# A change to a kernel

A Trainium2 kernel in Tile for eight cores. Each change is traced through the code before it is run; then its result is given, and at the end why.

## The inputs

From the reference program:

~~~python
D_MODEL = 1024
BATCH = 1
SEQ = 256
DEPTH = 2
CHUNK = 64
HEAD_DIM = 64
EPS = 1e-6
ATTN_HEADS = 8
ATTN_WIDTH = ATTN_HEADS * HEAD_DIM
LEFT_CHUNKS = 8
BAND_CHUNKS = LEFT_CHUNKS + 1
BAND_LEN = BAND_CHUNKS * CHUNK
MAX_REL = 128
REL_TABLE = MAX_REL + CHUNK
SSM_WIDTH = D_MODEL // 4
SSM_GROUP = 16
SSM_GROUPS = SSM_WIDTH // SSM_GROUP
SSM_STATE = 64
DT_MIN = 1e-3
DT_MAX = 1e-1
RET_HEADS = 4
RET_WIDTH = RET_HEADS * HEAD_DIM
ROPE_BASE = 10000.0
MIX_WIDTH = ATTN_WIDTH + SSM_WIDTH + RET_WIDTH
IN_WIDTH = 3 * ATTN_WIDTH + SSM_WIDTH + 4 * RET_WIDTH
N_GROUPS = 4
EXPERTS_PER_GROUP = 8
N_EXPERTS = N_GROUPS * EXPERTS_PER_GROUP
TOP_K = 2
EXPERT_FF = 256
kernel_name = "hybrid_streaming_encoder_hmoe"
~~~

The reference program's inputs, by name, type and shape, before any split over the cores:

~~~text
x: bfloat16 [1, 256, 1024]
c: bfloat16 [1, 1024]
norm1_g: bfloat16 [2, 1024]
norm2_g: bfloat16 [2, 1024]
w_ada: bfloat16 [2, 1024, 6144]
b_ada: bfloat16 [2, 6144]
w_in: bfloat16 [2, 1024, 2816]
attn_rel_bias: bfloat16 [2, 8, 192]
ssm_a_re: bfloat16 [2, 16, 64]
ssm_a_im: bfloat16 [2, 16, 64]
ssm_log_dt: bfloat16 [2, 16]
ssm_b_re: bfloat16 [2, 16, 64, 16]
ssm_b_im: bfloat16 [2, 16, 64, 16]
ssm_c_re: bfloat16 [2, 16, 16, 64]
ssm_c_im: bfloat16 [2, 16, 16, 64]
ssm_d: bfloat16 [2, 256]
ssm_w_glu: bfloat16 [2, 256, 256]
ssm_b_glu: bfloat16 [2, 256]
ret_gn_g: bfloat16 [2, 256]
w_out: bfloat16 [2, 1024, 1024]
moe_w_group: bfloat16 [2, 1024, 4]
moe_b_group: bfloat16 [2, 4]
moe_w_expert: bfloat16 [2, 1024, 32]
moe_b_expert: bfloat16 [2, 32]
moe_w_gate: bfloat16 [2, 32, 1024, 256]
moe_w_up: bfloat16 [2, 32, 1024, 256]
moe_w_down: bfloat16 [2, 32, 256, 1024]
final_g: bfloat16 [1024]
~~~

## The kernel

This version passes the check below. Parts that the changes do not touch are left out, as marked.

~~~python
import math
import numpy as np
import ml_dtypes
import concourse.bass as bass
from concourse import mybir
BF = mybir.dt.bfloat16
F32 = mybir.dt.float32
I32 = mybir.dt.int32
E = mybir.EngineType
A = mybir.ActivationFunctionType
O = mybir.AluOpType
X = mybir.AxisListType.X
# ... lines 13 to 15 left out
MAGIC = 12582912.0
C1 = 6.28125
C2 = 2.0 * math.pi - C1
# ... lines 19 to 38 left out
def _tables():
    bf = ml_dtypes.bfloat16
    ident = np.eye(128, dtype=np.float32)
    anti = ident[::-1].copy()
    ones = np.full((128, 128), 1.0 / 1024.0, np.float32)
# ... lines 44 to 67 left out
    lg = np.log1p(-np.exp2(-5.0 - np.arange(4)))
    dec = np.zeros((4, 128, 384), np.float32)
    for h in range(4):
        for j in range(128):
            for n in range(384):
                i, jj = (n, j) if n < 256 else (n - 128, j + 128)
                if i >= jj:
                    dec[h, j, n] = math.exp(lg[h] * (i - jj)) / 8.0
    return cst, sel.reshape(4, 512).astype(bf), dec.astype(bf)
def kernel(tc, ins, outs):
# ... lines 78 to 85 left out
    V, S, G, PE, SP = nc.vector, nc.scalar, nc.gpsimd, nc.tensor, nc.sync
    sync = mybir.DependencyInfo(mybir.DependencyClass.Sync, mybir.DependencyReason.DATA)
    def tt(o, a, b, op, e=None):
        return (e or V).tensor_tensor(out=o, in0=a, in1=b, op=op)
    def ts(o, a, s1, op0, s2=None, op1=None, e=None):
        kw = {} if op1 is None else dict(op1=op1)
        return (e or V).tensor_scalar(out=o, in0=a, scalar1=s1, scalar2=s2, op0=op0, **kw)
    def stt(o, a, s, b, op0, op1):
        return V.scalar_tensor_tensor(out=o, in0=a, scalar=s, in1=b, op0=op0, op1=op1)
# ... lines 95 to 99 left out
    ):
        def ps(dt=F32, name="ps"):
            return pm.tile([128, 512 if dt == F32 else 1024], dt, name=name, tag="ps")
# ... lines 103 to 106 left out
        h2k = [[kp.tile([128, 2, 512], BF, name=f"h2k{l}{j}") for j in range(2)] for l in range(2)]
        msk = [kp.tile([128, 2, 4], BF, name=f"msk{l}") for l in range(2)]
        cwk = [kp.tile([128, 2, 4], BF, name=f"cwk{l}") for l in range(2)]
        mrv = [[kp.tile([128, 8, 64], BF, name=f"mrv{l}{j}") for j in range(4)] for l in range(2)]
        hT1 = [[kp.tile([128, 4, 256], BF, name=f"hT1_{l}{j}") for j in range(2)] for l in range(2)]
        fin = [kp.tile([128, 2, 256], BF, name=f"fin{j}") for j in range(4)]
        shared = [t[:] for t in modp + yta + yts + ytr + sum(h2k, []) + msk + cwk + sum(mrv, []) + hT1[0] + hT1[1] + fin]
        with tc.collective(replica_groups=RG, shared_outs=shared, sems=len(shared)) as cc:
            nsem = [0]
            def xchg(dst, src, **kw):
                sem = cc.sems[nsem[0]]
                nsem[0] += 1
                inc = cc.remote_dma_broadcast_einops(dst, src, remote_sem=sem, **kw)
                cc.wait_inc(sem, inc, acquire=[dst])
            paced = []
            WINDOW = 4
            def pload(o, i):
                d = SP.dma_start(out=o, in_=i)
                if len(paced) >= WINDOW:
                    tc.add_manual_dep(d.ins, paced[-WINDOW].ins.name, sync, reason="pace")
                paced.append(d)
                return d
            ccol = kp.tile([128, 1], BF, name="ccol")
            SP.dma_start(out=ccol[:], in_=ins["c"][:, :].rearrange("o p -> p o"))
            wada = kp.tile([128, 6144], BF, name="wada", tag="wada")
            SP.dma_start(out=wada[:, 0:2048], in_=ins["w_ada"][0, :, 0:2048])
            xown = kp.tile([32, 1024], BF, name="xown")
            cst = kp.tile([128, 2304], BF, name="cst")
            SP.dma_start(out=cst[:, 0:256], in_=cst_d[:, 0:256])
            SP.dma_start(out=xown[:], in_=ins["x"][0, bass.ds(pid * 32, 32), :])
            rb = kp.tile([2, 192], BF, name="rb")
            bgl = kp.tile([1, 2, 256], BF, name="bgl")
            are = kp.tile([128, 2], BF, name="are")
            aim = kp.tile([128, 2], BF, name="aim")
            ldt = kp.tile([128, 2], BF, name="ldt")
            for g in range(2):
                G.dma_start(out=ldt[g * 64:(g + 1) * 64, :],
                            in_=bass.AP(ins["ssm_log_dt"][:, :].tensor, g, [[0, 64], [2, 2]]))
            G.dma_start(out=are[:], in_=ins["ssm_a_re"][:, :, :].rearrange("l g p -> (g p) l"))
            G.dma_start(out=aim[:], in_=ins["ssm_a_im"][:, :, :].rearrange("l g p -> (g p) l"))
# ... lines 147 to 152 stand in the diff
            onesrow = kp.tile([1, 32], BF, name="onesrow")
            V.memset(onesrow[:], 1.0)
            bbs = [kp.tile([128, 2, 32], BF, name=f"bb{l}") for l in range(2)]
            for l in range(2):
                V.memset(bbs[l][:], 0.0)
            cb = kp.tile([32, 2, 2, 128], BF, name="cb")
            V.memset(cb[:], 0.0)
            ident, ones = cst[:, 0:128], cst[:, 128:256]
# ... lines 161 to 180 left out
            plain = lambda o, i: SP.dma_start(out=o, in_=i)
            load_win(0, plain, range(2))
            rowsA = kp.tile([96, 128], BF, name="rowsA")
            SP.dma_start(out=rowsA[:], in_=ins["b_ada"][:, :].rearrange("l (j p) -> (l j) p", p=128))
            rowsB = kp.tile([40, 128], BF, name="rowsB")
            SP.dma_start(out=rowsB[0:16, :], in_=ins["norm1_g"][:, :].rearrange("l (j p) -> (l j) p", p=128))
            SP.dma_start(out=rowsB[16:32, :], in_=ins["norm2_g"][:, :].rearrange("l (j p) -> (l j) p", p=128))
            SP.dma_start(out=rowsB[32:40, :], in_=ins["final_g"][:].rearrange("(j p) -> j p", p=128))
            SP.dma_start(out=rb[:], in_=ins["attn_rel_bias"][:, :, :].rearrange("l h n -> (l h) n"))
# ... lines 190 to 193 left out
            dec = kp.tile([128, 384], BF, name="dec")
            gng = kp.tile([128, 2, 32], BF, name="gng")
            gnh = kp.tile([128, 2, 32], F32, name="gnh")
            mod = kp.tile([128, 96], F32, name="mod")
            bada = kp.tile([128, 96], F32, name="bada")
            gvec = kp.tile([128, 40], F32, name="gvec")
            scal = kp.tile([128, 4, 8], F32, name="scal")
# ... lines 201 to 206 stand in the diff
                    PE.matmul(p[:, j:j + 1], lhsT=w[:, (c0 % 48 + j) * 128:(c0 % 48 + j + 1) * 128],
                              rhs=cond[:], start=True, stop=True)
                m = kp.tile([128, n], F32, name=f"mods{i}")
                def go():
                    last = V.tensor_copy(m[:], p[:, 0:n])
                    xchg(modp[i][:], m[:], repeat="R p f -> S p R f")
                    return last
# ... lines 214 to 229 stand in the diff
                    S.activation(out=sq[:, 4 * j:4 * j + 4], in_=xT[:, 4 * j:4 * j + 4], func=A.Square)
                    for k in range(4 * j, 4 * j + 4):
                        PE.matmul(p[:, 0:32], lhsT=ones, rhs=sq[:, k, :], start=(k == 0), stop=(k == 7))
                if pre is not None:
                    pre()
                if nwarm:
                    warm(nwarm)
                m = wk.tile([128, 32], F32, name="nms")
                S.activation(out=m[:], in_=p[:, 0:32], func=A.Sqrt, bias=epst[:])
                xs = wk.tile([128, 8, 32], F32, name="nxs")
                r = wk.tile([128, 32], F32, name="nrs")
                rb_ = r[:].unsqueeze(1).to_broadcast([128, 4, 32])
                if r_first:
                    V.reciprocal(out=r[:], in_=m[:])
                    for j in range(2):
                        q = slice(4 * j, 4 * j + 4)
                        mark["x"] = tt(xs[:, q], xT[:, q], rb_, O.mult)
                    V.tensor_copy(rbx[:, 0:127], rb[:, 0:1].to_broadcast([2, 127]))
                    V.tensor_copy(rbx[:, 127:319], rb[:])
                    V.tensor_copy(rbx[:, 319:512], rb[:, 191:192].to_broadcast([2, 193]))
                    SP.dma_start(out=scr[:, :], in_=rbx[:])
                s, sh = scale_shift()
                sb = [s[:, 4 * j:4 * j + 4].unsqueeze(2).to_broadcast([128, 4, 32]) for j in range(2)]
                if not r_first:
                    for j in range(2):
                        q = slice(4 * j, 4 * j + 4)
                        tt(xs[:, q], xT[:, q], sb[j], O.mult)
                    mark["r"] = V.reciprocal(out=r[:], in_=m[:])
                if reload is not None:
                    S.activation(out=dmy[0:1, 1:2], in_=m[0:1, 0:1], func=reload, scale=0.0)
                qs = [slice(4 * j, 4 * j + 4) for j in range(2)]
                xr = [wk.tile([128, 4, 32], F32, name=f"nxr{j}") for j in range(2)]
# ... lines 262 to 277 stand in the diff
                    if l == 0:
                        mod_recv(0, 0, 16)
                    else:
                        mod_recv(2, 48, 16)
                    return make_scale(l, 0)
                h1b = [kp.tile([128, 4, 32], BF, name=f"h1b{l}{j}") for j in range(2)]
                last = norm(xT, ss, [t[:] for t in h1b], nwarm=(20 if l == 0 else 16), r_first=(l == 0), reload=reload, pre=pre)
                for j in range(2):
                    xchg(hT1[l][j][:], h1b[j][:], repeat="R p k t -> S p k (R t)")
                return last
            cosT, ssA, ssB = [], [], []
            def ssm_tables(l, extra=()):
                c2 = kp.tile([128, 512], BF, name=f"cosT{l}")
                s2 = kp.tile([128, 512], BF, name=f"sinA{l}")
                s3 = kp.tile([128, 512], BF, name=f"sinB{l}")
                jobs = [(o, s_, None) for o, s_ in extra] + [(c2[:, 0:256], 0.25, l), (s2[:, 0:256], 0.0, l)]
                fs, ks = [], []
                for i, (o, s_, l_) in enumerate(jobs):
                    n = 2 if l_ is None else 256
                    f = wk.tile([128, n], F32, name=f"scf{n}{i % 2}", tag=f"scf{n}{i % 2}")
                    if l_ is None:
                        ts(f[:], fr[:], s_, O.add)
                    else:
                        ts(f[:], trow, fr[:, l:l + 1], O.mult, s_, O.add)
                    fs.append(f)
                for i, (o, s_, l_) in enumerate(jobs):
                    n = 2 if l_ is None else 256
                    k_ = wk.tile([128, n], F32, name=f"sck{n}{i % 2}", tag=f"sck{n}{i % 2}")
                    ts(k_[:], fs[i][:], MAGIC, O.add, MAGIC, O.subtract)
                    ks.append(k_)
                for f, k_ in zip(fs, ks):
                    tt(f[:], f[:], k_[:], O.subtract)
                for f, (o, s_, l_) in zip(fs, jobs):
                    S.activation(out=o, in_=f[:], func=A.Sin, scale=TWO_PI)
                cosT.append(c2)
                ssA.append(s2)
                ssB.append(s3)
                def fin():
                    G.tensor_copy(c2[:, 256:512], c2[:, 0:256])
                    ts(s2[:, 256:512], s2[:, 0:256], -1.0, O.mult, e=G)
                    G.tensor_copy(s3[:, 0:256], s2[:, 0:256])
                    G.tensor_copy(s3[:, 256:512], s2[:, 0:256])
                return fin
            def ssm_weights(l):
# ... lines 322 to 324 left out
                ts(t1[:], br[:, l], wr[:, l:l + 1], O.mult)
                ts(t2[:], br[:, l], wi[:, l:l + 1], O.mult)
                for g in range(2):
                    q = slice(g * 64, (g + 1) * 64)
                    tt(bb[q, 0, g * 16:(g + 1) * 16], t1[q, 0, :], t2[q, 1, :], O.subtract)
                    tt(bb[q, 1, g * 16:(g + 1) * 16], t1[q, 1, :], t2[q, 0, :], O.add)
            def ssm_weights_t(l):
# ... lines 332 to 334 left out
                for j in range(2):
                    PE.transpose(p[0:32, j * 128:(j + 1) * 128], bb[:, j, :], ident)
# ... lines 337 to 339 left out
                for j in range(2):
                    PE.transpose(p[:, j * 32:(j + 1) * 32], cb[:, l, j, :], ident[0:32, 0:32])
                V.tensor_copy(cT[:, 0, :], p[:, 0:32])
                ts(cT[:, 1, :], p[:, 0:32], -1.0, O.mult)
                ts(cT[:, 2, :], p[:, 32:64], -1.0, O.mult)
                dg = kp.tile([32, 32], BF, name=f"dg{l}")
                ts(dg[:], ident[0:32, 0:32], dd[:, l:l + 1], O.mult)
                return bT, cT, dg
            def attn_bias(l):
# ... lines 349 to 351 left out
                b = kp.tile([128, 512], BF, name=f"bias{l}")
                tt(b[:], p[:], mask, O.add)
                return b
            S.activation(out=dmy[0:1, 0:1], in_=dmy[0:1, 1:2], func=A.Tanh)
            th = kp.tile([128, 1], F32, name="cth")
            S.activation(out=th[:], in_=ccol[:], func=A.Tanh, scale=0.5)
            cf = kp.tile([128, 1], F32, name="cf")
            ts(cf[:], ccol[:], 0.5, O.mult)
            stt(cond[:], th[:], 1.0, cf[:], O.add, O.mult)
            lamr, lami, dt = small("lamr"), small("lami"), small("dt")
# ... lines 362 to 372 stand in the diff
                    d = SP.dma_start(out=o, in_=i)
                    tc.add_manual_dep(d.ins, x.ins.name, sync, reason="behind the exchange")
                return ld
            load_win(0, behind(last), range(2, 5))
            SP.dma_start(out=cst[:, 256:512], in_=cst_d[:, 256:512])
            for j, nm in enumerate(("re", "im")):
                SP.dma_start(out=br[:, :, j, :], in_=ins["ssm_b_" + nm][:, :, :, :].rearrange("l g p c -> (g p) l c"))
            for j, nm in enumerate(("re", "im")):
                for g in range(2):
                    SP.dma_start(out=cb[g * 16:(g + 1) * 16, :, j, g * 64:(g + 1) * 64],
                                in_=ins["ssm_c_" + nm][:, g].rearrange("l c p -> c l p"))
            xT = kp.tile([128, 8, 32], F32, name="xT0")
            p = ps(BF)
            for k in range(8):
                PE.transpose(p[:, k * 32:(k + 1) * 32], xown[:, k * 128:(k + 1) * 128], ident[0:32, 0:32])
            V.tensor_copy(xT[:], p[:, 0:256].rearrange("p (k t) -> p k t", k=8))
            def rows_in():
# ... lines 390 to 408 stand in the diff
            SP.dma_start(out=hk[:], in_=bass.AP(scr[0:2, 0:384].tensor, 0, [[1, 128], [512, 2], [1, 384]]))
            SP.dma_start(out=dd[:], in_=ins["ssm_d"][:, :].rearrange("l p -> p l"))
            SP.dma_start(out=gng[:], in_=bass.AP(ins["ret_gn_g"][:, :].tensor, 0, [[0, 128], [32, 2], [1, 32]]))
            SP.dma_start(out=cst[:, 1152:1792], in_=cst_d[:, 1152:1792])
            SP.dma_start(out=dec[:], in_=dec_d[bass.ds(pid // 2, 1), :, :].rearrange("a p f -> p (a f)"))
            SP.dma_start(out=bgl[:], in_=ins["ssm_b_glu"][:, :].unsqueeze(0))
            SP.dma_start(out=cst[:, 1792:2304], in_=cst_d[:, 1792:2304])
            sn, cs = small("sn"), small("cs")
            ssm_tables(0, [(sn[:], 0.0), (cs[:], 0.25)])()
            S.activation(out=dmy[0:1, 3:4], in_=cs[0:1, 0:1], func=A.Exp, scale=0.0)
            G.tensor_scalar(out=gnh[:], in0=gng[:], scalar1=0.5, scalar2=None, op0=O.mult)
            tt(nr[:], rr[:], cs[:], O.mult)
            tt(ni[:], rr[:], sn[:], O.mult)
            ts(nr[:], nr[:], -1.0, O.add)
            t1_, t2_, t3_ = small("t1_"), small("t2_"), small("t3_")
            tt(t1_[:], ni[:], lami[:], O.mult)
            tt(wr[:], nr[:], lamr[:], O.mult)
            tt(t2_[:], ni[:], lamr[:], O.mult)
            tt(t3_[:], nr[:], lami[:], O.mult)
            tt(wr[:], wr[:], t1_[:], O.add)
            tt(wi[:], t2_[:], t3_[:], O.subtract)
            tt(wr[:], wr[:], den[:], O.mult)
            tt(wi[:], wi[:], den[:], O.mult)
            ssmw, bias = [], []
            wrt = kp.tile([128, 2, 8, 36], BF, name="wrt")
            rbb = kp.tile([1, 2, 36], BF, name="rbb")
            def load_router(l):
                pload(wrt[:, l, :, 0:4], ins["moe_w_group"][l].rearrange("(k p) f -> p k f", p=128))
                pload(wrt[:, l, :, 4:36], ins["moe_w_expert"][l].rearrange("(k p) f -> p k f", p=128))
            def load_wada(l, c0, n, after=None):
                for c in range(c0, c0 + n, 1024):
                    d = pload(wada[:, c:c + 1024], ins["w_ada"][l, :, c:c + 1024])
                    if after is not None:
# ... lines 442 to 453 left out
            def load_moe(l, after=None):
                ws = []
                for e in range(4):
# ... lines 457 to 460 left out
                    for k in (0, 4):
                        d = pload(gu[:, k:k + 4, 0, :], g_[:, k:k + 4, :])
                        if after is not None:
# ... lines 464 to 467 left out
                    ws.append((gu, d_))
# ... lines 469 to 472 left out
            SP.dma_start(out=rbb[:, :, 0:4], in_=ins["moe_b_group"][:, :].unsqueeze(0))
            SP.dma_start(out=rbb[:, :, 4:36], in_=ins["moe_b_expert"][:, :].unsqueeze(0))
            moew = load_moe(0)
            def mixers(l, hT, w, send):
# ... lines 477 to 492 left out
                if l == 0:
                    ssmw.append(ssm_weights_t(0))
                proj(pu, 32, 416, 4)
                if l == 0:
                    bias.append(attn_bias(0))
                bT, cT, dg = ssmw[l]
                u_ = wk.tile([32, 256], BF, name="u_")
                S.copy(out=u_[:], in_=pu[0:32, 0:256])
# ... lines 501 to 512 left out
                S.activation(out=q_[:], in_=pqk[0:64, 0:256], func=A.Copy, scale=0.125)
                b_ = wk.tile([128, 512], BF, name="b_", tag="b_")
                S.copy(out=b_[:], in_=pb[:])
                qr = wk.tile([64, 256], BF, name="qr")
                kr = wk.tile([64, 256], BF, name="kr")
                V.tensor_copy(k_[:], pqk[64:128, 0:256])
                tt(qr[:], r0[0:64, :], r1[0:64, :], O.add)
                tt(kr[:], r0[64:128, :], r1[64:128, :], O.add)
                ptm = ps(name="ptm")
                ptm3 = ptm[:].rearrange("p (i f) -> p i f", i=2)
                def token_major(i):
                    for k in range(8):
# ... lines 525 to 538 stand in the diff
                x0 = wk.tile([128, 512], BF, name="x0", tag="x0")
                x1 = wk.tile([128, 512], BF, name="x1", tag="x1")
                pz = ps(name="pzz")
                tt(z1[:, 256:512], b_[:, 0:256], ssA[l][:, 256:512], O.mult, e=G)
                tt(z0[:], b_[:], cosT[l][:], O.mult)
                tt(z1[:, 0:256], b_[:, 256:512], ssA[l][:, 0:256], O.mult)
                PE.matmul(pz[:, 0:256], lhsT=ident, rhs=z0[:, 0:256], start=True, stop=False)
                PE.matmul(pz[:, 256:512], lhsT=ident, rhs=z0[:, 256:512], start=False, stop=False)
                PE.matmul(pz[:, 0:256], lhsT=ident, rhs=z1[:, 0:256], start=False, stop=False)
                PE.matmul(pz[:, 256:512], lhsT=ident, rhs=z1[:, 256:512], start=False, stop=True)
                token_major(1)
                def scan(j):
                    c = slice(j * 256, (j + 1) * 256)
# ... lines 552 to 569 stand in the diff
                gg = wk.tile([128, 2, 32], F32, name="gg")
                tt(gg[:], vv[:, :, 128:160], gnh[:, l:l + 1, :].to_broadcast([128, 2, 32]), O.mult, e=G)
                tt(gt[:], gt[:], gg[:], O.mult, e=G)
                tt(gt[:], gt[:], gg[:], O.add, e=G)
                pyr = ps(name="pyr")
                PE.matmul(pyr[:, 0:64], lhsT=inn[:, 0:128], rhs=vv[:, 0, 64:128], start=True, stop=True)
                PE.matmul(pyr[:, 64:128], lhsT=inn[:, 128:256], rhs=vv[:, 0, 64:128], start=True, stop=False)
                PE.matmul(pyr[:, 64:128], lhsT=inn[:, 256:384], rhs=vv[:, 1, 64:128], start=False, stop=True)
                mv = wk.tile([128, 2, 2], F32, name="mv")
# ... lines 579 to 598 stand in the diff
                for j in range(1, 3):
                    PE.matmul(ppt[:, j * 128:(j + 1) * 128], lhsT=P_[:, j * 128:(j + 1) * 128], rhs=dgs[:, 1, :],
                              start=True, stop=True)
                py = ps(name="py")
                PE.matmul(py[0:32, 0:256], lhsT=dg[:], rhs=u_[:], start=True, stop=False)
                PE.matmul(py[0:32, 0:256], lhsT=cT[:, 2, :], rhs=x1[:, 0:256], start=False, stop=False)
                PE.matmul(py[0:32, 0:256], lhsT=cT[:, 0, :], rhs=x0[:, 0:256], start=False, stop=False)
                PE.matmul(py[0:32, 0:256], lhsT=cT[:, 2, :], rhs=x0[:, 256:512], start=False, stop=False)
                PE.matmul(py[0:32, 0:256], lhsT=cT[:, 1, :], rhs=x1[:, 256:512], start=False, stop=True)
                PT = wk.tile([128, 384], BF, name="PT")
                S.copy(out=PT[:], in_=ppt[:, 0:384])
                yr = wk.tile([128, 2, 32], F32, name="yr")
                for i in range(2):
                    stt(yr[:, i, :], pyr[:, i * 64:i * 64 + 32], mv[:, i, 0:1], gt[:, i, :], O.subtract, O.mult)
                yg = wk.tile([128, 2, 32], BF, name="yg")
                tt(yg[:], yr[:], rs[:].unsqueeze(2).to_broadcast([128, 2, 32]), O.mult)
# ... lines 615 to 618 left out
                for i in range(2):
                    PE.transpose(pyt[0:32, i * 128:(i + 1) * 128], yg[:, i, :], ident)
                ysT = wk.tile([32, 256], BF, name="ysT")
                S.activation(out=ysT[:], in_=py[0:32, 0:256], func=A.Gelu_apprx_tanh)
                send(1, ysT)
                ya = wk.tile([64, 256], BF, name="ya")
                S.copy(out=ya[:], in_=pya[0:64, 0:256])
# ... lines 626 to 630 left out
            for l in range(2):
                def send(j, src):
                    dst, h = ((yta, 4), (yts, 2), (ytr, 2))[j]
                    xchg(dst[l][:], src[:], rearrange="R (p h) (S t) -> S (R p) h t", sizes=dict(p=16, t=32, h=h))
# ... lines 635 to 639 left out
                def oproj(h, r_, last=False):
                    for m in range(8):
                        PE.matmul(po[:, m * 32:(m + 1) * 32], lhsT=wo[:, h, m * 128:(m + 1) * 128], rhs=r_,
                                  start=first[0], stop=(last and m == 7))
                        first[0] = False
                pg = ps(name="pg")
                for m in range(2):
                    PE.matmul(pg[:, m * 32:(m + 1) * 32], lhsT=bgl[:, l, m::2], rhs=onesrow[:], start=(m == 0), stop=False)
                ysh = wk.tile([128, 2, 32], F32, name="ysh")
                ts(ysh[:], ys[:], 0.5, O.mult)
# ... lines 650 to 656 left out
                S.activation(out=sg[:], in_=pg[:, 0:64], func=A.Tanh, scale=0.5)
                ys2 = wk.tile([128, 2, 32], BF, name="ys2")
                stt(ys2[:], sg[:].rearrange("p (a b) -> p a b", a=2), 1.0, ysh[:], O.add, O.mult)
                S.activation(out=dmy[0:1, 0:1], in_=sg[0:1, 0:1], func=A.Sqrt, scale=0.0)
                for h in range(2):
# ... lines 662 to 669 stand in the diff
                    g1 = mod[:, l * 48 + 16 + 4 * j: l * 48 + 20 + 4 * j].unsqueeze(2).to_broadcast([128, 4, 32])
# ... lines 671 to 718 stand in the diff
                PE.matmul(pp[:, 4:8], lhsT=full, rhs=msk[l][:, 0, :], start=False, stop=False)
                PE.matmul(pp[:, 8:12], lhsT=full, rhs=msk[l][:, 0, :], start=False, stop=False)
                PE.matmul(pp[:, 8:12], lhsT=full, rhs=msk[l][:, 1, :], start=False, stop=True)
                warm(6)
                sl = wk.tile([128, 8], F32, name="sl")
                tt(sl[:], pp[:, 0:8], mk8, O.mult)
                oh = wk.tile([128, 2, 4, CAP], BF, name="oh")
                for h in range(2):
                    tt(oh[:, h], slot.rearrange("p (e c) -> p e c", e=4),
                       sl[:, h * 4:h * 4 + 4].unsqueeze(2).to_broadcast([128, 4, CAP]), O.is_equal)
                ov = wk.tile([128, 1], F32, name="ov")
# ... lines 730 to 743 stand in the diff
                        for k in range(2 * j, 2 * j + 2):
                            PE.matmul(pgt[j][:, (k % 2) * 256:(k % 2 + 1) * 256],
                                      lhsT=h2k[l][k // 4][:, h, (k % 4) * 128:(k % 4 + 1) * 128],
                                      rhs=oh[:, h].rearrange("p e c -> p (e c)"),
                                      start=(h == 0 and k % 2 == 0), stop=(h == 1 and k % 2 == 1))
                hc = [wk.tile([128, 2, 256], BF, name=f"hc{j}", tag=("b_", "z0", "z1", "z")[j]) for j in range(4)]
                for j in range(4):
# ... lines 751 to 753 left out
                    else:
                        S.copy(out=o, in_=i_)
# ... lines 756 to 762 left out
                def scatter_matrix():
                    for h in range(2):
                        tt(woh[:, h], oh[:, h], cwk[l][:, h, :].unsqueeze(2).to_broadcast([128, 4, CAP]), O.mult, e=G)
# ... lines 766 to 768 left out
                    for a in range(2):
                        for h in range(2):
                            PE.transpose(pot[:, (a * 2 + h) * 128:(a * 2 + h + 1) * 128],
                                         woh[:, h, 2 * a:2 * a + 2, :].rearrange("p e c -> p (e c)"), ident)
                    for a in range(2):
                        S.copy(out=ohT[:, a, :].rearrange("p (s h q) -> p h s q", s=8, h=2),
                               in_=pot[:, a * 256:(a + 1) * 256].rearrange("p (h s q) -> p h s q", h=2, s=8))
                def gate_up(e):
# ... lines 777 to 786 left out
                    S.activation(out=a0[:], in_=pgu[:, 0:128], func=A.Silu)
# ... lines 788 to 797 left out
                def y_evac(py2, a):
                    y_ = [wk.tile([128, 512], BF, name=f"yy{a}{n}", tag=("x0", "x1", "scf2560", "sck2560")[a * 2 + n]) for n in range(2)]
                    V.tensor_copy(y_[0][:], py2[0][:])
                    S.copy(out=y_[1][:], in_=py2[1][:])
# ... lines 802 to 808 left out
                def overflow(es, acc):
                    ovw = wk.tile([128, 2, 4], F32, name="ovw")
                    ts(ovw[:].rearrange("p h e -> p (h e)"), sl[:], float(CAP) + 0.5, O.is_gt)
                    tt(ovw[:], ovw[:], cwk[l][:], O.mult)
                    if es[0] == 0:
                        for a in range(2):
                            pz = ps(BF, name="pz")
                            for k in range(4):
                                for h in range(2):
                                    PE.transpose(pz[:, (k * 2 + h) * 128:(k * 2 + h + 1) * 128],
                                                 h2k[l][a][:, h, k * 128:(k + 1) * 128], ident)
# ... lines 820 to 846 left out
                if l == 0:
                    ssmw.append(ssm_weights_t(1))
                    bias.append(attn_bias(1))
# ... lines 850 to 865 left out
                for j in range(4):
                    msrc = wk.tile([128, 2, 8, 32], BF, name=f"msrc{j}", tag=f"msrc{j % 2}", bufs=2)
                    for k in range(2):
                        m = 2 * j + k
                        src = acc[j][:, k * 256:(k + 1) * 256].rearrange("p (s t) -> p s t", s=8)
                        if j % 2 == 0:
                            ts(msrc[:, k], src, mod[:, g2o + m:g2o + m + 1], O.mult)
                        else:
                            last = S.activation(out=msrc[:, k], in_=src, func=A.Copy, scale=mod[:, g2o + m:g2o + m + 1])
                    xchg(mrv[l][j][:].rearrange("p r (k t) -> p r k t", k=2), msrc[:], rearrange="R p k S t -> S p R k t")
                if l == 0:
                    go()
                    def pl2(o, i):
                        d = pload(o, i)
                        tc.add_manual_dep(d.ins, last.ins.name, sync, reason="behind the exchange")
                    load_win(1, pl2, range(5, 9))
                    load_wada(1, 2048, 2048)
                S.activation(out=dmy[0:1, 2:3], in_=msrc[0:1, 1, 0, 0:1], func=A.Sqrt, scale=0.0)
                for j in range(2):
                    pz = ps(name="pz")
                    for i in range(2):
                        for r in range(8):
                            PE.matmul(pz[:, i * 64:(i + 1) * 64], lhsT=ident, rhs=mrv[l][2 * j + i][:, r, :],
                                      start=(i == 0 and r == 0), stop=(i == 1 and r == 7))
                    tt(xT2[:, 4 * j:4 * j + 4, :], pz[:, 0:128].rearrange("p (k t) -> p k t", k=4), xT1[:, 4 * j:4 * j + 4, :], O.add)
                xT = xT2
                if l == 0:
                    send_h1(1, xT)
# ... lines 894 to 897 left out
            sq = wk.tile([128, 8, 32], BF, name="nsq")
            yb = kp.tile([128, 8, 32], BF, name="yb")
            pn = ps(name="pn")
            pys = [ps(BF, name=f"pys{j}") for j in range(2)]
            for j in range(2):
                q = slice(4 * j, 4 * j + 4)
                S.activation(out=sq[:, q], in_=xT[:, q], func=A.Square)
                tt(yb[:, q], xT[:, q], gvec[:, 32 + 4 * j:36 + 4 * j].unsqueeze(2).to_broadcast([128, 4, 32]), O.mult)
                for k in range(4 * j, 4 * j + 4):
                    PE.matmul(pn[0:32, 0:1], lhsT=sq[:, k, :], rhs=ones[:, 0:1], start=(k == 0), stop=(k == 7))
                for k in range(4):
                    PE.transpose(pys[j][0:32, k * 128:(k + 1) * 128], yb[:, 4 * j + k, :], ident)
            rf = wk.tile([32, 2], F32, name="rf")
            S.activation(out=rf[:, 0:1], in_=pn[0:32, 0:1], func=A.Sqrt, bias=epst[0:32, :])
            V.reciprocal(out=rf[:, 1:2], in_=rf[:, 0:1])
            yo = [kp.tile([32, 256], BF, name=f"yo{j}") for j in range(4)]
            for j in (0, 2, 1, 3):
                src = pys[j // 2][0:32, (j % 2) * 256:(j % 2 + 1) * 256]
                if j < 2:
                    ts(yo[j][:], src, rf[:, 1:2], O.mult)
                else:
# ... lines 919 to 922 stand in the diff
~~~

## The check

Each version is built for the chip and then run in the instruction-level simulator with its race detector on. The run must end, and the outputs must be finite and agree with the reference within bounds. A version can fail by a data race, a semaphore race, a deadlock, NaN or inf, wrong values, a read of memory that it has not written, or a refusal by the build. The simulator fills memory that was never written with NaN and refuses most reads of bytes that still belong to an earlier tile. Tile gives a tile its slot at its first write; tiles of one tag take their slots in the order in which the code first writes them, while other ready work may be reordered; a deadlock over slots is found when the kernel is built. The race detector takes semaphore waits and drains, with what follows from them, as order. Queue order serves between TensorE's matmuls and transposes, except in the row-tile case below; on another engine it does not order a compute instruction's write after an earlier compute instruction's read, whatever the distance. It also counts as data races, when nothing orders them, two engines on one PSUM bank and 32-partition quadrant, reads included; two matmuls from different row tiles of one tiling mode into one bank and quadrant; and two Pool instructions in which different Q7 cores both read or both write the same 16 partitions, the cores being counted from each operand's start partition. A wait on an engine's compute instruction covers its earlier compute instructions. Most reads of SBUF or PSUM bytes last written under another tensor's name are refused, padding included.

## Change 1, to the kernel above

~~~diff
--- before.py
+++ after.py
@@ -147,6 +147,8 @@
             dmy = kp.tile([128, 4], F32, name="dmy")
             epst = kp.tile([128, 1], F32, name="epst")
             V.memset(dmy[:], 0.0)
+            econ = kp.tile([128, 2], F32, name="econ")
+            G.memset(econ[:], math.e)
             V.memset(epst[:], EPS)
             nhalf = kp.tile([128, 2], F32, name="nhalf")
             V.memset(nhalf[:], -0.5)
@@ -201,6 +203,10 @@
             cond = kp.tile([128, 1], BF, name="cond")
             small = lambda nm: kp.tile([128, 2], F32, name=nm)
             mark = {}
+            fills = []
+            def fill():
+                if fills:
+                    next(fills[0], None)
             def mod_send(i, w, c0, n):
                 p = ps(name="pmod")
                 for j in range(n):
@@ -214,16 +220,19 @@
                 return go
             def mod_recv(i, c0, n):
                 V.tensor_reduce(out=mod[:, c0:c0 + n], in_=modp[i][:].rearrange("p r j -> p j r"), axis=X, op=O.add)
+                fill()
                 tt(mod[:, c0:c0 + n], mod[:, c0:c0 + n], bada[:, c0:c0 + n], O.add)
+                fill()
             def make_scale(l, which):
                 sc = mod[:, l * 48 + which * 24 + 8: l * 48 + which * 24 + 16]
                 stt(scal[:, l * 2 + which, :], sc, 1.0, gvec[:, which * 16 + l * 8: which * 16 + l * 8 + 8], O.add, O.mult)
+                fill()
                 return scal[:, l * 2 + which, :], mod[:, l * 48 + which * 24: l * 48 + which * 24 + 8]
             def warm(n):
                 pw = ps(name="pw")
                 for i in range(n):
                     PE.matmul(pw[:, 0:256], lhsT=ident, rhs=cst[:, 0:256], start=(i == 0), stop=(i == n - 1))
-            def norm(xT, scale_shift, outs_bf, out_f=None, nwarm=0, r_first=False, reload=A.Exp, pre=None):
+            def norm(xT, scale_shift, outs_bf, nwarm=0, r_first=False, reload=A.Exp, pre=None):
                 sq = wk.tile([128, 8, 32], BF, name="nsq")
                 p = ps(name="pn")
                 for j in range(2):
@@ -262,16 +271,13 @@
                 shb = [sh[:, q].unsqueeze(2).to_broadcast([128, 4, 32]) for q in qs]
                 for j in range(2):
                     tt(xr[j][:], xs[:, qs[j]], sb[j] if r_first else rb_, O.mult)
-                if out_f is None:
-                    for j in range(2):
-                        last = tt(outs_bf[j], xr[j][:], shb[j], O.add)
-                    return last
+                    fill()
                 for j in range(2):
                     last = tt(outs_bf[j], xr[j][:], shb[j], O.add)
-                for j in range(2):
-                    tt(xr[j][:], xr[j][:], shb[j], O.add, e=(G if j else V))
-                for j in range(2):
-                    tt(out_f[:, qs[j]], xr[j][:], outs_bf[j], O.subtract, e=(G if j else V))
+                    fill()
+                if fills:
+                    for _ in fills.pop():
+                        pass
                 return last
             def send_h1(l, xT, reload=A.Exp, pre=None):
                 def ss():
@@ -362,11 +368,8 @@
             nr, ni, den, wr, wi, t0 = (small(n) for n in ("nr", "ni", "den", "wr", "wi", "t0"))
             ar, ai, rr, kk, fr = (small(n) for n in ("ar", "ai", "rr", "kk", "fr"))
             go = mod_send(0, wada, 0, 16)
-            S.activation(out=dt[:], in_=ldt[:], func=A.Exp)
-            V.tensor_copy(lamr[:], are[:])
-            tt(ar[:], lamr[:], dt[:], O.mult)
-            S.activation(out=rr[:], in_=ar[:], func=A.Exp)
             S.activation(out=dmy[0:1, 0:1], in_=epst[0:1, 0:1], func=A.Sqrt, scale=0.0)
+            G.tensor_tensor(out=dt[:], in0=econ[:], in1=ldt[:], op=O.pow)
             last = go()
             def behind(x):
                 def ld(o, i):
@@ -390,19 +393,30 @@
                 pT = ps(BF)
                 PE.transpose(pT[:, 0:96], rowsA[:], ident[0:96, 0:96])
                 PE.transpose(pT[:, 96:136], rowsB[:], ident[0:40, 0:40])
+                V.tensor_copy(lamr[:], are[:])
+                tt(ar[:], lamr[:], dt[:], O.mult)
+                G.tensor_tensor(out=rr[:], in0=econ[:], in1=ar[:], op=O.pow)
                 V.tensor_copy(bada[:], pT[:, 0:96])
                 V.tensor_copy(gvec[:], pT[:, 96:136])
+            def fill_ops():
                 V.tensor_copy(lami[:], aim[:])
                 tt(den[:], lamr[:], lamr[:], O.mult)
+                yield
                 tt(ai[:], lami[:], dt[:], O.mult)
+                yield
+                ts(kk[:], ai[:], 1.0 / (2 * math.pi), O.mult)
+                yield
+                ts(kk[:], kk[:], MAGIC, O.add, MAGIC, O.subtract)
                 tt(t0[:], lami[:], lami[:], O.mult)
-                ts(kk[:], ai[:], 1.0 / (2 * math.pi), O.mult)
+                yield
+                stt(fr[:], kk[:], -C1, ai[:], O.mult, O.add)
+                yield
+                stt(fr[:], kk[:], -C2, fr[:], O.mult, O.add)
                 tt(den[:], den[:], t0[:], O.add)
-                ts(kk[:], kk[:], MAGIC, O.add, MAGIC, O.subtract)
+                yield
+                ts(fr[:], fr[:], 1.0 / (2 * math.pi), O.mult)
                 V.reciprocal(out=den[:], in_=den[:])
-                stt(fr[:], kk[:], -C1, ai[:], O.mult, O.add)
-                stt(fr[:], kk[:], -C2, fr[:], O.mult, O.add)
-                ts(fr[:], fr[:], 1.0 / (2 * math.pi), O.mult)
+            fills.append(fill_ops())
             last = send_h1(0, xT, reload=A.Sin, pre=rows_in)
             load_win(0, behind(mark["x"]), range(5, 9))
             SP.dma_start(out=cst[:, 512:1152], in_=cst_d[:, 512:1152])
@@ -525,14 +539,16 @@
                         PE.matmul(ptm[:, i * 256:i * 256 + 160], lhsT=rhs(k)[:, i * 128:(i + 1) * 128],
                                   rhs=w[:, k, 256:416], start=(k == 0), stop=(k == 7))
                 token_major(0)
-                pin = ps(name="pin")
-                PE.matmul(pin[:, 0:256], lhsT=kr[:, 0:128], rhs=qr[:], start=True, stop=True)
-                PE.matmul(pin[:, 256:384], lhsT=kr[:, 128:256], rhs=qr[:, 128:256], start=True, stop=True)
                 pssc = ps(name="psc")
                 PE.matmul(pssc[:, 0:128], lhsT=ident, rhs=bias[l][:, 0:128], start=True, stop=False)
                 PE.matmul(pssc[:, 0:128], lhsT=q_[:, 0:128], rhs=k_[:, 0:128], start=False, stop=True)
                 PE.matmul(pssc[:, 256:512], lhsT=ident, rhs=bias[l][:, 256:512], start=True, stop=False)
                 PE.matmul(pssc[:, 256:512], lhsT=q_[:, 128:256], rhs=k_[:], start=False, stop=True)
+                pin = ps(name="pin")
+                PE.matmul(pin[:, 0:256], lhsT=kr[:, 0:128], rhs=qr[:], start=True, stop=True)
+                PE.matmul(pin[:, 256:384], lhsT=kr[:, 128:256], rhs=qr[:, 128:256], start=True, stop=True)
+                innf = wk.tile([128, 384], BF, name="innf")
+                S.copy(out=innf[:], in_=pin[:, 0:384])
                 z0 = wk.tile([128, 512], BF, name="z0", tag="z0")
                 z1 = wk.tile([128, 512], BF, name="z1", tag="z1")
                 z = wk.tile([128, 512], BF, name="z", tag="z")
@@ -552,18 +568,18 @@
                     V.tensor_tensor_scan(out=z[:, c], data0=rr[:, l:l + 1].to_broadcast([128, 256]),
                                          data1=pz[:, c], initial=0.0, op0=O.mult, op1=O.add)
                 inn = wk.tile([128, 384], BF, name="inn")
-                tt(inn[:], pin[:, 0:384], dec[:], O.mult)
+                tt(inn[:], innf[:], dec[:], O.mult, e=G)
                 mx = wk.tile([128, 2], F32, name="mx")
                 V.reduce_max(out=mx[:, 0:1], in_=pssc[:, 0:128], axis=X, negate=True)
                 V.reduce_max(out=mx[:, 1:2], in_=pssc[:, 256:512], axis=X, negate=True)
+                P_ = wk.tile([128, 384], BF, name="P_")
+                sm = wk.tile([128, 2], F32, name="sm")
+                S.activation(out=P_[:, 0:128], in_=pssc[:, 0:128], func=A.Exp, bias=mx[:, 0:1], accum_out=sm[:, 0:1])
+                S.activation(out=P_[:, 128:384], in_=pssc[:, 256:512], func=A.Exp, bias=mx[:, 1:2], accum_out=sm[:, 1:2])
                 vv = wk.tile([128, 2, 160], BF, name="vv")
                 S.copy(out=vv[:], in_=ptm3[:, :, 0:160])
                 gt = wk.tile([128, 2, 32], F32, name="gt")
                 S.activation(out=gt[:], in_=ptm3[:, :, 128:160], func=A.Tanh, scale=0.5)
-                P_ = wk.tile([128, 384], BF, name="P_")
-                sm = wk.tile([128, 2], F32, name="sm")
-                S.activation(out=P_[:, 0:128], in_=pssc[:, 0:128], func=A.Exp, bias=mx[:, 0:1], accum_out=sm[:, 0:1])
-                S.activation(out=P_[:, 128:384], in_=pssc[:, 256:512], func=A.Exp, bias=mx[:, 1:2], accum_out=sm[:, 1:2])
                 S.activation(out=dmy[0:1, 0:1], in_=epst[0:1, 0:1], func=A.Gelu_apprx_tanh, scale=0.0)
                 scan(0)
                 tt(x1[:, 0:256], z[:, 0:256], ssB[l][:, 0:256], O.mult, e=G)
@@ -579,20 +595,20 @@
                 st6 = [wk.tile([128, 6], F32, name=f"st6{i}") for i in range(2)]
                 vr = wk.tile([128, 2], F32, name="vr")
                 rs = wk.tile([128, 2], F32, name="rs")
-                for i in range(2):
-                    V.bn_stats(out=st6[i][:], in_=pyr[:, i * 64:(i + 1) * 64])
+                scan(1)
                 dgs = wk.tile([128, 2, 128], BF, name="dgs")
                 V.reciprocal(out=sm[:], in_=sm[:])
                 for i in range(2):
-                    V.bn_aggr(out=mv[:, i, :], in_=st6[i][:])
+                    V.bn_stats(out=st6[i][:], in_=pyr[:, i * 64:(i + 1) * 64])
                 for i in range(2):
                     ts(dgs[:, i, :], ident, sm[:, i:i + 1], O.mult)
+                for i in range(2):
+                    V.bn_aggr(out=mv[:, i, :], in_=st6[i][:])
+                tt(x0[:], z[:], cosT[l][:], O.mult)
                 ts(vr[:], mv[:, :, 1], EPS, O.add)
                 G.tensor_tensor(out=rs[:], in0=vr[:], in1=nhalf[:], op=O.pow)
-                scan(1)
                 warm(4)
                 msend = mod_send(1 + 2 * l, wada, 16 + 48 * l, 32)
-                tt(x0[:], z[:], cosT[l][:], O.mult)
                 tt(x1[:, 256:512], z[:, 256:512], ssB[l][:, 256:512], O.mult)
                 ppt = ps(name="ppt")
                 PE.matmul(ppt[:, 0:128], lhsT=P_[:, 0:128], rhs=dgs[:, 0, :], start=True, stop=True)
@@ -662,8 +678,20 @@
                     oproj(6 + h, yr[:, h, :])
                 for h in range(2):
                     oproj(4 + h, ys2[:, h, :], last=(h == 1))
-                warm(5)
                 mod_recv(1 + 2 * l, 16 + 48 * l, 32)
+                s_, sh_ = make_scale(l, 1)
+                shh = wk.tile([128, 8], BF, name="shh")
+                shl = wk.tile([128, 8], BF, name="shl")
+                V.tensor_copy(shh[:], sh_)
+                tt(shl[:], sh_, shh[:], O.subtract)
+                pc = ps(name="pc")
+                PE.matmul(pc[0:32, 0:36], lhsT=onesrow[:], rhs=rbb[:, l, :], start=True, stop=False)
+                for hl in (shh, shl):
+                    for k in range(8):
+                        PE.matmul(pc[0:32, 0:36], lhsT=hl[:, k:k + 1].to_broadcast([128, 32]), rhs=wrt[:, l, k, :],
+                                  start=False, stop=(hl is shl and k == 7))
+                pcs = wk.tile([32, 36], F32, name="pcs")
+                S.copy(out=pcs[:], in_=pc[0:32, 0:36])
                 xT1 = kp.tile([128, 8, 32], F32, name=f"x1T{l}")
                 qs = [slice(4 * j, 4 * j + 4) for j in range(2)]
                 for j in range(2):
@@ -671,48 +699,84 @@
                     tt(xT1[:, qs[j]], po[:, 128 * j:128 * j + 128].rearrange("p (k t) -> p k t", k=4), g1, O.mult)
                 for j in range(2):
                     tt(xT1[:, qs[j]], xT1[:, qs[j]], xT[:, qs[j]], O.add)
-                h2l = kp.tile([128, 8, 32], BF, name=f"h2l{l}")
+                sq = wk.tile([128, 8, 32], BF, name="nsq")
+                pn = ps(name="pn")
+                for j in range(2):
+                    S.activation(out=sq[:, qs[j]], in_=xT1[:, qs[j]], func=A.Square)
+                    for k in range(4 * j, 4 * j + 4):
+                        PE.matmul(pn[:, 0:32], lhsT=ones, rhs=sq[:, k, :], start=(k == 0), stop=False)
+                        PE.matmul(pn[0:32, 32:33], lhsT=sq[:, k, :], rhs=ones[:, 0:1], start=False, stop=(k == 7))
+                xs = wk.tile([128, 8, 32], F32, name="nxs")
+                xh = wk.tile([128, 8, 32], BF, name="xh")
+                xl = wk.tile([128, 8, 32], BF, name="xl")
+                for j in range(2):
+                    tt(xs[:, qs[j]], xT1[:, qs[j]], s_[:, qs[j]].unsqueeze(2).to_broadcast([128, 4, 32]), O.mult)
+                for j in range(2):
+                    V.tensor_copy(xh[:, qs[j]], xs[:, qs[j]])
+                for j in range(2):
+                    tt(xl[:, qs[j]], xs[:, qs[j]], xh[:, qs[j]], O.subtract, e=(G if j else V))
+                m = wk.tile([128, 33], F32, name="nmr")
+                S.activation(out=m[:], in_=pn[:, 0:33], func=A.Sqrt, bias=epst[:])
+                r = wk.tile([128, 33], F32, name="nrr")
+                V.reciprocal(out=r[:], in_=m[:])
+                S.activation(out=dmy[0:1, 1:2], in_=m[0:1, 0:1], func=A.Exp, scale=0.0)
+                pr = ps(name="pr")
+                for k in range(8):
+                    PE.matmul(pr[0:32, 0:36], lhsT=xh[:, k, :], rhs=wrt[:, l, k, :], start=(k == 0), stop=False)
+                for k in range(8):
+                    PE.matmul(pr[0:32, 0:36], lhsT=xl[:, k, :], rhs=wrt[:, l, k, :], start=False, stop=(k == 7))
                 h2b = kp.tile([128, 8, 32], BF, name=f"h2b{l}")
-                norm(xT1, lambda: make_scale(l, 1), [h2b[:, 0:4], h2b[:, 4:8]], h2l, nwarm=8)
+                xr = [wk.tile([128, 4, 32], F32, name=f"nxr{j}") for j in range(2)]
+                rb_ = r[:, 0:32].unsqueeze(1).to_broadcast([128, 4, 32])
+                shb = [sh_[:, q].unsqueeze(2).to_broadcast([128, 4, 32]) for q in qs]
+                tt(xr[0][:], xs[:, qs[0]], rb_, O.mult)
+                lg = wk.tile([32, 36], F32, name="lg")
+                stt(lg[:], pr[0:32, 0:36], r[0:32, 32:33], pcs[:], O.mult, O.add)
+                tt(xr[1][:], xs[:, qs[1]], rb_, O.mult)
+                gm = wk.tile([32, 8], F32, name="gm")
+                V.reduce_max(out=gm[:, 0:1], in_=lg[:, 0:4], axis=X)
+                tt(h2b[:, qs[0]], xr[0][:], shb[0], O.add)
+                mk = wk.tile([32, 4], F32, name="mk")
+                ts(mk[:], lg[:, 0:4], gm[:, 0:1], O.is_ge, -1.0, O.add)
+                tt(h2b[:, qs[1]], xr[1][:], shb[1], O.add)
+                em = wk.tile([32, 4, 8], F32, name="em")
+                stt(em[:], mk[:].unsqueeze(2).to_broadcast([32, 4, 8]), 1e30,
+                    lg[:, 4:36].rearrange("p (g e) -> p g e", g=4), O.mult, O.add)
+                em2 = em[:].rearrange("p g e -> p (g e)")
+                ts(gm[:, 1:2], gm[:, 0:1], -1.0, O.mult)
+                m8 = wk.tile([32, 8], F32, name="m8")
+                V.max(out=m8[:], in_=em2)
+                pk = ps(BF, name="pk")
+                for k in range(8):
+                    PE.transpose(pk[0:32, k * 128:(k + 1) * 128], h2b[:, k, :], ident)
+                h2t = [wk.tile([32, 512], BF, name=f"h2t{j}") for j in range(2)]
+                mks = kp.tile([32, 32], BF, name=f"mks{l}")
+                ts(mks[:], em2, m8[:, 1:2], O.is_ge)
+                xchg(msk[l][:], mks[:], rearrange="R (h p) (S e) -> S (R p) h e", sizes=dict(p=16, e=4))
+                ts(gm[:, 4:5], m8[:, 0:1], -1.0, O.mult)
+                warm(14)
+                ge = wk.tile([32, 4], F32, name="ge")
+                ee = wk.tile([32, 32], F32, name="ee")
+                S.copy(out=h2t[0][:], in_=pk[0:32, 0:512])
+                xchg(h2k[l][0][:], h2t[0][:], repeat="R (h p) f -> S (R p) h f", sizes=dict(p=16))
+                S.copy(out=h2t[1][:], in_=pk[0:32, 512:1024])
+                xchg(h2k[l][1][:], h2t[1][:], repeat="R (h p) f -> S (R p) h f", sizes=dict(p=16))
+                S.activation(out=ge[:], in_=lg[:, 0:4], func=A.Exp, bias=gm[:, 1:2], accum_out=gm[:, 2:3])
+                S.activation(out=ee[:], in_=em2, func=A.Exp, bias=gm[:, 4:5])
+                S.activation(out=dmy[0:1, 2:3], in_=ee[0:1, 0:1], func=A.Silu, scale=0.0)
+                cw = wk.tile([32, 32], F32, name="cw")
+                stt(cw[:], em2, m8[:, 1:2], ee[:], O.is_ge, O.mult)
+                V.reduce_sum(out=gm[:, 3:4], in_=cw[:], axis=X)
+                tt(gm[:, 3:4], gm[:, 3:4], gm[:, 2:3], O.mult)
+                V.reciprocal(out=gm[:, 3:4], in_=gm[:, 3:4])
+                cwb = kp.tile([32, 32], BF, name=f"cwb{l}")
+                ts(cwb[:], cw[:], gm[:, 3:4], O.mult)
+                xchg(cwk[l][:], cwb[:], rearrange="R (h p) (S e) -> S (R p) h e", sizes=dict(p=16, e=4))
                 if l == 0:
                     wada = kp.tile([128, 6144], BF, name="wada", tag="wada")
                     win.append(kp.tile([128, 8, 448], BF, name="win", tag="win"))
                     load_wada(1, 0, 2048)
                     load_win(1, pload, range(5))
-                pr = ps(name="pr")
-                for k in range(8):
-                    PE.matmul(pr[0:32, 0:36], lhsT=h2b[:, k, :], rhs=wrt[:, l, k, :], start=(k == 0), stop=False)
-                pk = ps(BF, name="pk")
-                for k in range(8):
-                    PE.transpose(pk[0:32, k * 128:(k + 1) * 128], h2b[:, k, :], ident)
-                h2t = [wk.tile([32, 512], BF, name=f"h2t{j}") for j in range(2)]
-                PE.matmul(pr[0:32, 0:36], lhsT=onesrow[:], rhs=rbb[:, l, :], start=False, stop=False)
-                for k in range(8):
-                    PE.matmul(pr[0:32, 0:36], lhsT=h2l[:, k, :], rhs=wrt[:, l, k, :], start=False, stop=(k == 7))
-                gm = wk.tile([32, 8], F32, name="gm")
-                V.reduce_max(out=gm[:, 0:1], in_=pr[0:32, 0:4], axis=X)
-                mk = wk.tile([32, 4], F32, name="mk")
-                ts(mk[:], pr[0:32, 0:4], gm[:, 0:1], O.is_ge, -1.0, O.add)
-                em = wk.tile([32, 4, 8], F32, name="em")
-                stt(em[:], mk[:].unsqueeze(2).to_broadcast([32, 4, 8]), 1e30,
-                    pr[0:32, 4:36].rearrange("p (g e) -> p g e", g=4), O.mult, O.add)
-                em2 = em[:].rearrange("p g e -> p (g e)")
-                m8 = wk.tile([32, 8], F32, name="m8")
-                V.max(out=m8[:], in_=em2)
-                mks = kp.tile([32, 32], BF, name=f"mks{l}")
-                ts(mks[:], em2, m8[:, 1:2], O.is_ge)
-                xchg(msk[l][:], mks[:], rearrange="R (h p) (S e) -> S (R p) h e", sizes=dict(p=16, e=4))
-                warm(14)
-                for j in range(2):
-                    S.copy(out=h2t[j][:], in_=pk[0:32, j * 512:(j + 1) * 512])
-                    xchg(h2k[l][j][:], h2t[j][:], repeat="R (h p) f -> S (R p) h f", sizes=dict(p=16))
-                ts(gm[:, 1:2], gm[:, 0:1], -1.0, O.mult)
-                ts(gm[:, 4:5], m8[:, 0:1], -1.0, O.mult)
-                ge = wk.tile([32, 4], F32, name="ge")
-                S.activation(out=ge[:], in_=pr[0:32, 0:4], func=A.Exp, bias=gm[:, 1:2], accum_out=gm[:, 2:3])
-                ee = wk.tile([32, 32], F32, name="ee")
-                S.activation(out=ee[:], in_=em2, func=A.Exp, bias=gm[:, 4:5])
-                S.activation(out=dmy[0:1, 2:3], in_=ee[0:1, 0:1], func=A.Silu, scale=0.0)
                 mk8 = msk[l][:].rearrange("p h e -> p (h e)")
                 pp = ps(name="pp")
                 PE.matmul(pp[:, 0:8], lhsT=tri, rhs=mk8, start=True, stop=False)
@@ -730,14 +794,6 @@
                 V.reduce_max(out=ov[:], in_=pp[:, 8:12], axis=X)
                 ovi = wk.tile([128, 1], I32, name="ovi")
                 ts(ovi[:], ov[:], float(CAP) + 0.5, O.is_gt)
-                cw = wk.tile([32, 32], F32, name="cw")
-                stt(cw[:], em2, m8[:, 1:2], ee[:], O.is_ge, O.mult)
-                V.reduce_sum(out=gm[:, 3:4], in_=cw[:], axis=X)
-                tt(gm[:, 3:4], gm[:, 3:4], gm[:, 2:3], O.mult)
-                V.reciprocal(out=gm[:, 3:4], in_=gm[:, 3:4])
-                cwb = kp.tile([32, 32], BF, name=f"cwb{l}")
-                ts(cwb[:], cw[:], gm[:, 3:4], O.mult)
-                xchg(cwk[l][:], cwb[:], rearrange="R (h p) (S e) -> S (R p) h e", sizes=dict(p=16, e=4))
                 pgt = [ps(name=f"pgt{j}") for j in range(4)]
                 for j in range(4):
                     for h in range(2):
@@ -919,4 +975,4 @@
                     S.activation(out=yo[j][:], in_=src, func=A.Copy, scale=rf[:, 1:2])
             for j in (0, 2, 1, 3):
                 xchg(fin[j][:], yo[j][:], repeat="R (p h) f -> S (R p) h f", sizes=dict(p=16))
-                SP.dma_start(out=out[0].rearrange("(q h) f -> q h f", h=2)[:, :, 256 * j:256 * j + 256], in_=fin[j][:])
+                (SP if j < 2 else S).dma_start(out=out[0].rearrange("(q h) f -> q h f", h=2)[:, :, 256 * j:256 * j + 256], in_=fin[j][:])
~~~

### Trace

1. Hunks in order.
- 147: new tile `econ` [128,2] F32, filled by a Pool memset.
- 201/214: `fills`, `fill()` and calls to it in `mod_recv` and `make_scale`; `norm` loses `out_f`.
- 262: `norm` steps the generator and drains it at its end.
- 362/390: `dt` and `rr` move from ScalarE Exp to Pool pow; the lam/fr arithmetic becomes `fill_ops`.
- 525/552/579: `pin` is written after `pssc`; new `innf`; `inn` goes to Pool; P_ comes before vv; `scan(1)` moves earlier.
- 662: the scale is made early; new `shh`, `shl`, PSUM tile `pc`, `pcs`.
- 671: the second norm is inlined; PSUM tile `pn` holds columns 0 to 32; new `xh`, `xl`, `m`/`r` [128,33], `lg`; router and sends reordered.
- 730: `cw` and its exchange leave this place.
- 919: half of the output stores move to ScalarE's queue.

2. Does `econ` have a writer before its readers? `G.memset(econ[:], math.e)` stands before `G.tensor_tensor(out=dt[:], in0=econ[:], in1=ldt[:], op=O.pow)`, and `ldt` is filled by two DMAs covering partitions 0-63 and 64-127. Everything is SBUF, which Pool may use, and `nhalf` already feeds a Pool pow. e to the power ldt is Exp(ldt). Tile orders the producers and readers.

3. Does the generator run each value after its operands? `rows_in` is `pre` and writes `lamr`, `ar`, `rr`, `bada`, `gvec` before `scale_shift()` in the same `norm`. The generator first writes `lami` and `den`; then `ai` from `lami` and `dt`; `kk` from `ai`; the rounded `kk` and `t0`; `fr` from `kk` and `ai`; `fr` again, and `den + t0`; then the scale of `fr` and the reciprocal. Each step follows its inputs. Calls in the first norm: two in `mod_recv`, one in `make_scale`, two in the xr loop, two in the add loop, so seven, after which `for _ in fills.pop(): pass` runs the tail. `fr` is complete before `ssm_tables(0, ...)`. Later norms find `fills` empty, and `if fills:` skips.

4. The mixers hunk. `S.copy(out=innf[:], in_=pin[:, 0:384])` reads columns 0-255 and 256-383, which the two `pin` matmuls write over 128 partitions. Each has `start=True`; the second clears bits and not data, and nothing accumulates later. Pool then multiplies `innf` and `dec`, both SBUF, so no PSUM operand reaches Pool. `scan(1)` writes z columns 256-511 before `tt(x0[:], z[:], ...)` reads all of z; `scan(0)` precedes both. `st6` is written by `bn_stats` before `bn_aggr`; `mv` before `vr`. The names all have writers.

5. The `pc` tile. `mod_recv(1 + 2*l, 16 + 48*l, 32)` fills mod columns 16-47 for l=0, and `make_scale(0, 1)` reads scale 32-39 and shift 24-31: inside. `pc[0:32, 0:36]` opens with `start=True`, then sixteen matmuls with start False add, the last with stop when `hl is shl and k == 7`. `pcs` reads exactly [0:32, 0:36]. The stationary operand is a [128,1] column broadcast to 32 along the free dimension, with partitions still from dim 0, so its shape is right: 32 output partitions.

6. The `pn` tile: which bytes are written? For j=0, k=0: `PE.matmul(pn[:, 0:32], lhsT=ones, rhs=sq[:, k, :], start=(k == 0), stop=False)` clears the bank over all four quadrants and writes columns 0-31 on partitions 0-127. Then `PE.matmul(pn[0:32, 32:33], lhsT=sq[:, k, :], rhs=ones[:, 0:1], start=False, ...)` has a 32-column stationary operand and writes column 32 on partitions 0-31; the bit there is clear, so it overwrites. At k=4 both add. At k=7 both add and the second has stop. So the accumulation itself is right, as the Trainium skill's PSUM page gives clear bits an overwrite and set bits an add.

7. Which bytes are read? `m = wk.tile([128, 33], F32, name="nmr")` and `S.activation(out=m[:], in_=pn[:, 0:33], func=A.Sqrt, bias=epst[:])`. The operand is 128 partitions by 33 columns. Column 32 on partitions 32-127 is read. Does any matmul of this `pn` write it? The only writer of column 32 names `pn[0:32, 32:33]`. The other writer stops at column 31. The `first_mm` clear touches bits, not data, by the PSUM page. For column 32, the second matmul writes only quadrant 0. So 96 words of the operand have no writer under this tile.

8. Could another line fill them? `pn = ps(name="pn")` is a plain pool tile, and no memset or engine write to it stands between its allocation and the activation; the printed hunk is continuous there. The slot belongs to tag "ps", whose earlier tiles are many (`pw`, `pin`, `pyr`, `ptm`, others), so those words hold either bytes last written under another tensor's name, or, if no earlier tile reached them, the NaN fill. The check refuses the former and the latter is a read of unwritten memory. The read happens on every schedule, at layer 0, since it depends only on the access pattern.

9. Does a later use matter? `r[0:32, 32:33]` and `r[:, 0:32]` avoid the bad words, so values might be unaffected; but the read in the activation comes first, and `V.reciprocal(out=r[:], in_=m[:])` also covers all 128 by 33.

10. Remaining places. `pr` opens with start at k=0 and closes at the last `xl` matmul; `lg` reads [0:32, 0:36], all written. Algebraically the logits are r times the scaled product plus `pcs`: consistent with the old sum. `pk` is filled over [0:32, 0:1024] by eight transposes before the copies. `gm` columns 0 to 4 each have a writer before being read: 0 and 1, 4, then 2 by accum_out, then 3. `cw` needs `ee`, written above it. The `xchg` order changes the semaphore index alike on all cores, since it comes from one counter. The `wada` slot is retaken after its last printed read in `mod_send`. PSUM live tiles there are `po`, `pc`, `pn`, `pr`, `pk`, with reads that release each; nothing printed forms a cycle, though the pool's slot count is left out. The output stores on ScalarE's queue read `fin[j]` after the exchange's wait.

11. Weighing: the only fault found is certain on every schedule, the activation reading column 32 of `pn` on partitions 32-127. The forecast is a refused read of stale or unwritten PSUM at layer 0's second norm, ahead of any NaN or value comparison.

Verdict before the run: it reads memory that it has not written, or goes out of bounds (chance of passing: 4 in 100).

### Result

The version read memory that it had not written, or went out of bounds.

~~~text
concourse.bass_interp.WorkerFailure: Worker process crashed during simulation: 1 (exit code 1), 4 (exit code 1), 6 (exit code 1), 7 (exit code 1), 8 (exit code 1)
Worker 1 raised RuntimeError: Attempt to read data for psum tensor pn_807 (id: 28) accessed memory that's potentially conflicting with
- pyr_596 (line 102, id: 18)
(The other workers' errors are in this exception's `raised`, and on stderr.)
~~~

## Trying a fix

Step 7 found it, with steps 8 and 9. Worker 1's `pn_807` is the inlined norm's `pn`; `pyr_596`, made at line 102, is the other tensor named on those bytes. The repair must restrict the column 32 reads to partitions 0-31, in the activation and the reciprocal alike.

~~~diff
--- before.py
+++ after.py
@@ -717,7 +717,9 @@
                     tt(xl[:, qs[j]], xs[:, qs[j]], xh[:, qs[j]], O.subtract, e=(G if j else V))
                 m = wk.tile([128, 33], F32, name="nmr")
-                S.activation(out=m[:], in_=pn[:, 0:33], func=A.Sqrt, bias=epst[:])
+                S.activation(out=m[:, 0:32], in_=pn[:, 0:32], func=A.Sqrt, bias=epst[:])
+                S.activation(out=m[0:32, 32:33], in_=pn[0:32, 32:33], func=A.Sqrt, bias=epst[0:32, :])
                 r = wk.tile([128, 33], F32, name="nrr")
-                V.reciprocal(out=r[:], in_=m[:])
+                V.reciprocal(out=r[:, 0:32], in_=m[:, 0:32])
+                V.reciprocal(out=r[0:32, 32:33], in_=m[0:32, 32:33])
                 S.activation(out=dmy[0:1, 1:2], in_=m[0:1, 0:1], func=A.Exp, scale=0.0)
                 pr = ps(name="pr")
~~~

Both activations now read only words that `pn`'s matmuls write, and each reciprocal reads only what an activation wrote. The later uses, `r[:, 0:32]` and `r[0:32, 32:33]`, are covered. No tile, slot or exchange is added. The remaining risk is a fault behind the crash: values of the rewritten router, a race in the reordered mixers, or a left-out line. The trace and a recount of the printed lines show none, so passing is likely. Chance of passing: 86 in 100.

The patched version stopped with an error in the simulator.

~~~text
concourse.bass_interp.WorkerFailure: Worker process crashed during simulation: 1 (exit code 1), 2 (exit code 1), 3 (exit code 1), 4 (exit code 1), 5 (exit code 1), 6 (exit code 1), 7 (exit code 1), 8 (exit code 1)
Worker 1 raised RuntimeError: Attempt to read from psum tensor pn_807 but that data is in the middle of an accumulation group.
(The other workers' errors are in this exception's `raised`, and on stderr.)
~~~

### A second try, on top of the first

The first fault is gone: the message no longer names another tensor. A second one shows: worker 1's read of `pn_807` finds an accumulation group still open. The wide matmul into `pn[:, 0:32]` opens the bank on all four quadrants at k=0 and carries `stop=False` through k=7. The only stop is on the narrow matmul into `pn[0:32, 32:33]`, which names quadrant 0 alone, so partitions 32-127 stay open. The passing kernel's `pz` and `pp` let one last stop close other columns, but over the same 128 partitions. Change 1 set this off by moving the stop to the narrow matmul. A repair needs a last matmul that spans all 128 partitions with stop. Holding back the wide k=7 matmul does this and leaves no narrow matmul after the stop. `pc` and `pr` stop over their whole height.

~~~diff
--- before.py
+++ after.py
@@ -705,6 +705,8 @@
                     S.activation(out=sq[:, qs[j]], in_=xT1[:, qs[j]], func=A.Square)
                     for k in range(4 * j, 4 * j + 4):
-                        PE.matmul(pn[:, 0:32], lhsT=ones, rhs=sq[:, k, :], start=(k == 0), stop=False)
-                        PE.matmul(pn[0:32, 32:33], lhsT=sq[:, k, :], rhs=ones[:, 0:1], start=False, stop=(k == 7))
+                        if k < 7:
+                            PE.matmul(pn[:, 0:32], lhsT=ones, rhs=sq[:, k, :], start=(k == 0), stop=False)
+                        PE.matmul(pn[0:32, 32:33], lhsT=sq[:, k, :], rhs=ones[:, 0:1], start=False, stop=False)
+                PE.matmul(pn[:, 0:32], lhsT=ones, rhs=sq[:, 7, :], start=False, stop=True)
                 xs = wk.tile([128, 8, 32], F32, name="nxs")
                 xh = wk.tile([128, 8, 32], BF, name="xh")
~~~

The wide matmul at k=0 still comes first and clears the bits; the one for k=7 now comes last and stops the group on all four quadrants. Both column ranges still sum eight terms. The narrow activation stands behind the wide one, so it too should find the group closed. Risks are a scheduler that moves the last wide matmul ahead of a narrow one, and faults in the later code, which has not been shown to run. Chance of passing: 83 in 100.

The patched version passed the check.

The pass confirms the split reads and reciprocal with the full-height last stop; it was not run on a chip. The patch cures both faults, adds an activation and a reciprocal, and keeps the change; the moved stop was not tested alone. Try 1's "show none" was false: the printed wide `stop=False` was the second fault. Its "must restrict" is too strong: giving the 96 words a writer, by a VectorE memset of column 32 ahead of the matmuls, would also answer the first fault. Try 2's "A repair needs a last matmul that spans all 128 partitions" is too strong: separate PSUM tiles with their own stops would serve.

## Why change 1 failed

The deciding rule for the first fault is the check's: most reads of SBUF or PSUM bytes last written under another tensor's name are refused, and this activation's read was. Before the change, the second norm read only the 32 columns that its matmul had written over all 128 partitions, and that same matmul carried `stop=(k == 7)`.

The second fault has its own rule, which the runs bear out: the simulator refuses a read of PSUM while its accumulation group is open, and a stop closes the group only on the quadrants that its matmul writes. One stop may close other columns of the bank, but not other quadrants.

For the chip, not run: only the checker objects. `first_mm` clears bits, not data, says the Trainium skill's PSUM page, so the 96 words hold stale numbers. The reciprocal carried them from `m` into `r`; the other printed uses are `r[:, 0:32]`, `r[0:32, 32:33]` and `m[0:1, 0:1]`, none of which touches the 96 results. The same page says that `last_mm` has no observable effect on hardware, so the place of the stop changes no sum there.

The trace in hindsight. The forecast was right about the failing version. Step 7 decided it, with step 8 naming `pyr` among the possible earlier owners; 96 words recounts correctly. It did not foresee the second fault: step 6 sees that "the second has stop" and concludes "So the accumulation itself is right". That holds for the bits and the sums, but the simulator still counted a group as open.

One false step, 3: after seven calls it says "`for _ in fills.pop(): pass` runs the tail". The generator has six yields, so the seventh `next` already runs the last part, and the drain finds nothing left; the conclusion that `fr` is complete in time stands.

The first result settles step 8's alternative: worker 1 met an earlier tile's bytes, not the NaN fill. The layer is not in the message. Step 10's view on slots leaned on the left-out slot count, and its list of PSUM tiles omits the `pw` that `warm(14)` takes before `pk` is copied out; the failing version was built and reached the simulator, and the patched version, which adds no tile, ran to the end, so that doubt closes.

To carry over. When two matmuls with different partition extents share a PSUM tile, compare each rectangle read with the union of the rectangles written under that tile's name, and check that the group has been stopped on every quadrant that is read.
